# A change to a kernel

A Trainium2 kernel in raw Bass. Each change is traced through the code before it is run; then its result is given, and at the end why.

## The inputs

From the reference program:

~~~python
D_MODEL = 1024
BATCH = 1
SEQ = 256
DEPTH = 1
HEAD_DIM = 64
DSA_GROUPS = ((128, 1), (512, 4), (2048, 16))
DSA_HEADS_PER_GROUP = 4
DSA_HEADS = DSA_HEADS_PER_GROUP * len(DSA_GROUPS)
MOBA_HEADS = 8
MOBA_BLOCK = 256
MOBA_TOPK = 3
MOBA_Q_CHUNK = 64
D_FF = ((8 * D_MODEL // 3 + 127) // 128) * 128
DSA_WIDTH = DSA_HEADS * HEAD_DIM
MOBA_WIDTH = MOBA_HEADS * HEAD_DIM
DSA_OUT = DSA_HEADS_PER_GROUP * HEAD_DIM
IN_WIDTH = 3 * DSA_WIDTH + 3 * MOBA_WIDTH + 2 * D_MODEL
EPS = 1e-6
NEG = -1e30
f32 = jnp.float32
DEPTH_2 = 2
N_Q_A = 16
N_KV_A = 2
GROUP_A = N_Q_A // N_KV_A
WINDOW = 128
BLOCK = 128
N_H_B = 16
ROT_DIM = HEAD_DIM // 4
ROPE_THETA = 500000.0
D_FF_2 = -(-8 * D_MODEL // (3 * 256)) * 256
N_MIXERS = 2
N_A = (DEPTH_2 + 1) // 2
N_B = DEPTH_2 // 2
QKV_A = (N_Q_A + 2 * N_KV_A) * HEAD_DIM
QKV_B = 3 * N_H_B * HEAD_DIM
_drawn_inputs = setup_inputs
def setup_inputs(seed=0):
    out = dict(first_inputs(seed))
    for name, value in second_inputs(seed + 1).items():
        if name != "x":
            out[name + "_2"] = value
    return out
def setup_inputs(seed=0):
    import zlib
    import numpy as np
    out = dict(_drawn_inputs(seed))
    spreads = {}
    factors = {'norm_ffn1': 5.695,
     'norm_mix': 6.612,
     'norm_ffn2': 7.26,
     'norm_final': 2.768,
     'ada_b_2': 3.764,
     'norm1_g_2': 4.204,
     'q_norm_a_2': 8.0,
     'k_norm_a_2': 8.0,
     'sinks_a_2': 32.297,
     'norm2_g_2': 6.08}
    for name, (base, spread) in spreads.items():
        noise = np.random.default_rng([zlib.crc32(name.encode()), seed]).standard_normal(out[name].shape)
        drawn = base * np.exp(spread * noise) if base else spread * noise
        out[name] = __import__('jax').numpy.asarray(drawn.astype(out[name].dtype))
    for name, factor in factors.items():
        out[name] = (out[name] * factor).astype(out[name].dtype)
    return out
~~~

## The kernel

This version passes the check below. Parts that the changes do not touch are left out, as marked.

~~~python
from contextlib import ExitStack
import numpy as np
import concourse.bass as bass
from concourse import mybir
F32 = mybir.dt.float32
F32R = mybir.dt.float32r
I32 = mybir.dt.int32
ALU = mybir.AluOpType
ACT = mybir.ActivationFunctionType
AX = mybir.AxisListType
P = 128
T = 256
# ... lines 13 to 24 left out
SEG = 384
# ... lines 26 to 44 left out
    slot, before, count = [], [], []
# ... lines 46 to 138 left out
def program(nc, inp, out):
    with ExitStack() as ctx:
# ... lines 141 to 173 left out
        soft = overlay("soft", 46 * T, [P, 3, 3, SEG])
        probT = overlay("probT", 46 * T + 9 * SEG, [P, 3, SEG])
        z_buf = overlay("z_buf", 46 * T, [P, 4, 2, SEG])
        sp_buf = overlay("sp_buf", 46 * T + 8 * SEG, [P, 2, 2, SEG])
# ... lines 178 to 332 left out
        def _(act):
# ... lines 334 to 488 left out
            def attention(k, jobs):
                a = A[k]
                def exps(j):
# ... lines 492 to 495 left out
                    if joint:
                        act.activation(soft[:, b, 0:n, 0:P], soft[:, b, 0:n, 0:P], ACT.Exp, bias=stat[:, b, 4:5],
                                       scale=0.125, accum_out=stat[:, b, 8:9])
                        act.activation(soft[:, b, 0:n, P:SEG], soft[:, b, 0:n, P:SEG], ACT.Exp, bias=stat[:, b, 6:7],
                                       scale=0.125, accum_out=stat[:, b, 10:11]).then_inc(a["exp"], 1)
                        return
                    for s in range(n):
                        act.activation(soft[:, b, s, 0:P], soft[:, b, s, 0:P], ACT.Exp, bias=stat[:, b, 4 + s:5 + s],
                                       scale=0.125, accum_out=stat[:, b, 8 + s:9 + s])
                        i = act.activation(soft[:, b, s, P:SEG], soft[:, b, s, P:SEG], ACT.Exp,
# ... lines 506 to 530 left out
            def stick():
                act.preload_act_table_set("natural_log_exp_and_others")
                def log_sum(j):
# ... lines 534 to 536 left out
                    act.activation(sp_buf[:, j % 2], z_buf[:, j % 4], ACT.Abs).then_inc(S["abs"], 1)
                    act.wait_ge(S["abs"], j + 1)
                    act.activation(sp_buf[:, j % 2], sp_buf[:, j % 2], ACT.Exp, scale=-1.0).then_inc(S["e"], 1)
                    act.wait_ge(S["e"], j + 1)
                    act.activation(sp_buf[:, j % 2], sp_buf[:, j % 2], ACT.Ln, bias=1.0).then_inc(S["ln"], 1)
# ... lines 542 to 762 left out
        def _(dve):
# ... lines 764 to 770 left out
            def ada(n):
# ... lines 772 to 774 left out
                if k == 0:
                    if q >= 2:
                        dve.wait_ge(mod_ps, 2 * (q - 1))
                    V.tensor_scalar(acc, ada_raw[:, n % ADA_SLOTS, :], cond[:, 0:1], None, ALU.mult) \
                        .then_inc(ada_used, 1)
                else:
                    dve.wait_ge(ada_used, n)
                    V.scalar_tensor_tensor(acc, ada_raw[:, n % ADA_SLOTS, :], cond[:, k:k + 1], acc, ALU.mult,
                                           ALU.add).then_inc(ada_used, 1)
            def mod_job(q, h):
# ... lines 785 to 787 left out
                if kind in GATE:
                    i = GATE.index(kind)
                    dve.wait_ge(gate_in[i], 16 * (layer + 1))
                    V.tensor_tensor(gate[:, i, half(h)], gate[:, i, half(h)], ps[:, 3, :], ALU.add) \
# ... lines 792 to 794 left out
                V.tensor_reduce(mod[:, layer, part], ps[:, 3, :].rearrange("p (t n) -> p t n", t=4), AX.X, ALU.add) \
# ... lines 796 to 798 left out
                V.tensor_tensor(mod[:, layer, part], mod[:, layer, part], bias, ALU.add).then_inc(mod_bias, 1)
                if kind in SCALE and h == 1:
                    which = SCALE.index(kind)
                    dve.wait_ge(mod_bias, 8 * layer + 4 * which + 4)
                    V.scalar_tensor_tensor(mod_g[:, layer, which, :], mod[:, layer, 8 * kind:8 * kind + 8], 1.0,
                                           vec_t[:, 32 + 8 * layer + 16 * which:40 + 8 * layer + 16 * which], ALU.add,
                                           ALU.mult).then_inc(modg_done, 1)
            def add_to_x(stage, t, h, factor=None, gated=None):
# ... lines 807 to 812 left out
                if gated is not None:
                    i, count = gated
                    V.tensor_tensor(xn[:, t, half(h)], src, gate[:, i, half(h)], ALU.mult).then_inc(x_mul, 1)
                    dve.wait_ge(x_mul, 4 * count + 2 * t + h + 1)
                    V.tensor_tensor(dst, dst, xn[:, t, half(h)], ALU.add).then_inc(x_new, 1)
                elif factor is not None:
                    V.scalar_tensor_tensor(dst, src, factor, dst, ALU.mult, ALU.add).then_inc(x_new, 1)
                else:
                    V.tensor_tensor(dst, dst, src, ALU.add).then_inc(x_new, 1)
            def norm_rstd(n, t):
# ... lines 823 to 828 left out
                for h in range(2):
                    if n == 3:
                        if t == 0 and h == 0:
                            dve.wait_ge(final_in, 16)
                        V.scalar_tensor_tensor(x[:, t, half(h)], x[:, t, half(h)], rstd[:, i:i + 1],
                                               final_g[:, half(h)], ALU.mult, ALU.mult).then_inc(x_final, 1)
                    else:
                        V.tensor_scalar(xn[:, t, half(h)], x[:, t, half(h)], rstd[:, i:i + 1], None, ALU.mult) \
# ... lines 837 to 841 left out
            def norm_mul(n, t, h):
                gain, shift = shifted[n]
                dve.wait_ge(tx_done, TX_BASE[n] + 2 * t + h + 1)
                for c in range(4 * h, 4 * h + 4):
                    V.tensor_scalar(xn[:, t, c * P:(c + 1) * P], turned_x(t, h, c), gain[:, c:c + 1], shift[:, c:c + 1],
                                    ALU.mult, ALU.add).then_inc(h_mod, 1)
# ... lines 848 to 852 left out
            def norm_lo(n, t, h):
# ... lines 854 to 858 left out
                for c in range(4 * h, 4 * h + 4):
                    V.scalar_tensor_tensor(h_lo_t[:, c, tok(t)], turned_x(t, h, c), vec_t[:, 8 * n + c:8 * n + c + 1],
                                           h_hi_t[:, c, tok(t)].bitcast(F32), ALU.mult, ALU.subtract) \
                        .then_inc(h_lo, 1)
            def ffn(f, n, then, factor=None, gated=None):
                late = f < 2
                def hidden(p, t):
# ... lines 866 to 874 left out
                    if late:
                        V.scalar_tensor_tensor(hid[:, p % 2, t, :], up, rstd[:, i:i + 1], silu_g[:, t, :],
                                               ALU.mult, ALU.mult).then_inc(hid_done, 1)
                    else:
                        V.tensor_tensor(hid[:, p % 2, t, :], silu_g[:, t, :], up, ALU.mult).then_inc(hid_done, 1)
# ... lines 880 to 904 left out
                def add(t):
# ... lines 906 to 939 left out
                add(0)
# ... lines 941 to 957 left out
                add(1)
# ... lines 959 to 988 left out
            def attention(k, jobs):
                a = A[k]
                def front(j):
# ... lines 992 to 995 left out
                    for s in range(n):
                        i = V.scalar_tensor_tensor(soft[:, b, s, :], dist(segs[s][6]), segs[s][7],
                                                   ps[:, SCORES + s, 0:SEG],
                                                   ALU.mult, ALU.add)
                    i.then_inc(a["moved"], 1)
                    dve.wait_ge(a["moved"], j + 1)
                    if joint:
                        V.tensor_reduce(stat[:, b, 0:1], soft[:, b, 0:n, 0:P], AX.XY, ALU.max)
                        V.tensor_reduce(stat[:, b, 2:3], soft[:, b, 0:n, P:SEG], AX.XY, ALU.max).then_inc(a["max"], 1)
                        dve.wait_ge(a["max"], j + 1)
                        V.tensor_scalar(stat[:, b, 4:7:2], stat[:, b, 0:3:2], -0.125, None, ALU.mult) \
                            .then_inc(a["nmax"], 1)
                        return
                    V.tensor_reduce(stat[:, b, 0:2], soft[:, b, 0:2, 0:P], AX.X, ALU.max)
                    V.tensor_reduce(stat[:, b, 2:4], soft[:, b, 0:2, P:SEG], AX.X, ALU.max).then_inc(a["max"], 1)
                    dve.wait_ge(a["max"], j + 1)
                    V.tensor_scalar(stat[:, b, 4:8], stat[:, b, 0:4], -0.125, None, ALU.mult).then_inc(a["nmax"], 1)
                def back(j):
# ... lines 1014 to 1019 left out
                    if joint:
                        V.tensor_scalar(soft[:, b, 0:n, 0:P], soft[:, b, 0:n, 0:P], stat[:, b, 0:1], None, ALU.mult)
                        V.tensor_scalar(soft[:, b, 0:n, P:SEG], soft[:, b, 0:n, P:SEG], stat[:, b, 2:3], None,
                                        ALU.mult).then_inc(a["probs"], 1)
                        return
                    for s in range(n):
                        V.tensor_scalar(soft[:, b, s, 0:P], soft[:, b, s, 0:P], stat[:, b, s:s + 1], None, ALU.mult)
                        i = V.tensor_scalar(soft[:, b, s, P:SEG], soft[:, b, s, P:SEG], stat[:, b, 2 + s:3 + s], None,
                                            ALU.mult)
                    i.then_inc(a["probs"], 1)
                return front, back
            def merge():
                def gated(b, first, bank, s):
                    g = qkv[:, first + 2 * b:first + 2 * b + 2, :]
                    V.tensor_tensor(g, g, ps[:, bank + b, :].rearrange("p (c n) -> p c n", c=2), ALU.mult) \
# ... lines 1035 to 1047 left out
                for b in range(4):
# ... lines 1049 to 1055 left out
                    V.tensor_tensor(qkv[:, 30 + 2 * b:32 + 2 * b, :], qkv[:, 30 + 2 * b:32 + 2 * b, :],
                                    qkv[:, 38 + 2 * b:40 + 2 * b, :], ALU.add).then_inc(merge_m, 1)
# ... lines 1058 to 1061 left out
            def angles():
# ... lines 1063 to 1076 left out
                V.tensor_scalar(rope[:, 2, 0, :], inv, rope[:, 5, 0, 0:1], None, ALU.mult)
                chain(V.tensor_scalar(rope[:, 2, 1, :], inv, rope[:, 5, 1, 0:1], None, ALU.mult))
                chain(V.tensor_scalar(rope[:, 3, :], rope[:, 2, :], float(1.0 / TWO_PI), magic, ALU.mult, ALU.add))
                chain(V.tensor_scalar(rope[:, 5, :], rope[:, 3, :], -magic, None, ALU.add))
                chain(V.scalar_tensor_tensor(rope[:, 2, :], rope[:, 5, :], -c1, rope[:, 2, :], ALU.mult, ALU.add))
                V.scalar_tensor_tensor(rope[:, 4, :], rope[:, 5, :], -c2, rope[:, 2, :], ALU.mult, ALU.add) \
                    .then_inc(rope_s, 1)
                dve.wait_ge(rope_s, 1)
                V.scalar_tensor_tensor(rope[:, 2, :], rope[:, 5, :], -c3, rope[:, 4, :], ALU.mult, ALU.add) \
# ... lines 1086 to 1089 left out
                V.tensor_scalar(rope[:, 5, :], rope[:, 3, :], -1.0, None, ALU.mult).then_inc(rope_s, 1)
# ... lines 1091 to 1093 left out
                chain(V.tensor_scalar(rope[:, 4, :], rope[:, 2, :], -1.0, float(np.pi / 2), ALU.mult, ALU.add))
            def gqa():
                u0, v0 = BASE["qkv_a"], BASE["wo_a"]
                spins = [0]
                def spin(tile, heads, t):
# ... lines 1099 to 1102 left out
                    V.tensor_tensor(rot[:, 0, 0:heads, :], tile[:, :, 0:16], cos, ALU.mult)
                    V.tensor_tensor(rot[:, 1, 0:heads, 0:8], tile[:, :, 8:16], sin[0], ALU.mult)
                    V.tensor_tensor(rot[:, 1, 0:heads, 8:16], tile[:, :, 0:8], sin[1], ALU.mult).then_inc(G["spun"], 1)
                    dve.wait_ge(G["spun"], k + 1)
                    return V.tensor_tensor(tile[:, :, 0:16], rot[:, 0, 0:heads, :], rot[:, 1, 0:heads, :], ALU.add)
                def sums(e):
                    t, o = PREPS[e]
                    dve.wait_ge(G["square"], e + 1)
                    if o is None:
                        V.tensor_reduce(qk_sum[:, t, 16:18], qk_sq[:, t, 0:2, :], AX.X, ALU.add).then_inc(G["sum"], 1)
                    else:
                        V.tensor_reduce(qk_sum[:, t, 8 * o:8 * o + 8], qk_sq[:, o], AX.X, ALU.add) \
                            .then_inc(G["sum"], 1)
                def keys(e):
# ... lines 1117 to 1119 left out
                    for kv in range(2):
                        i = V.scalar_tensor_tensor(k_tok[:, t, 2 * kv, :], ps[:, 3 * t, kv * HD:(kv + 1) * HD],
                                                   qk_root[:, t, 16 + kv:17 + kv], qk_gain[:, 1, :], ALU.mult, ALU.mult)
# ... lines 1123 to 1127 left out
                def queries(e):
# ... lines 1129 to 1131 left out
                    V.tensor_tensor(q_tok[:, t, heads, :], ps[:, 1 + 3 * t + o, :].rearrange("p (h d) -> p h d", h=8),
                                    qk_gain[:, 0:1, :].broadcast_to([P, 8, HD]), ALU.mult).then_inc(G["gained"], 1)
                    dve.wait_ge(G["gained"], e + 1)
                    spin(q_tok[:, t, heads, :], 8, t).then_inc(G["tok"], 1)
                def scales(e):
# ... lines 1137 to 1139 left out
                    V.tensor_scalar(q_scale[:, t, heads], qk_root[:, t, heads], -0.125, None, ALU.mult) \
                        .then_inc(G["scaled"], 1)
                def front(i):
# ... lines 1143 to 1147 left out
                    mask = dist(0)[:, 0:P] if t == 0 else dist(0)[:, P:SEG]
                    for s in range(2):
                        h = 2 * (m - m % 2) + m % 2 + 2 * s
                        k = V.tensor_tensor_reduce(soft_a[:, i % 4, s, 0:n], ps[:, 6 + i % 2, s * n:(s + 1) * n], mask,
                                                   q_scale[:, t, h:h + 1], sinks_neg[:, h:h + 1], ALU.add, ALU.min,
                                                   top_neg[:, t, h:h + 1])
                    k.then_inc(G["front"], 1)
                    if i % 2 == 1:
                        quad = slice(4 * (m // 2), 4 * (m // 2) + 4)
                        dve.wait_ge(G["front"], i + 1)
                        V.tensor_tensor(below[:, t, quad], sinks[:, quad], top_neg[:, t, quad], ALU.add) \
                            .then_inc(G["below"], 1)
                def normalise(k):
# ... lines 1161 to 1165 left out
                    V.tensor_tensor(sink_e[:, t, quad], sink_e[:, t, quad], pv[:, :, HD], ALU.add).then_inc(G["den"], 1)
# ... lines 1167 to 1169 left out
                    V.tensor_tensor(y_tok[:, t, quad, :], pv[:, :, 0:HD],
                                    sink_e[:, t, quad].unsqueeze(2).broadcast_to([P, 4, HD]), ALU.mult) \
                        .then_inc(G["y"], 1)
                def y_lo(k):
                    t, o = k // 2, k % 2
                    dve.wait_ge(h_hi, H_BASE["y2"] + k + 1)
                    V.tensor_tensor(h_lo_t[:, 4 * o:4 * o + 4, tok(t)], ps[:, 0, :].rearrange("p (m n) -> p m n", m=4),
                                    h_hi_t[:, 4 * o:4 * o + 4, tok(t)].bitcast(F32), ALU.subtract).then_inc(h_lo, 1)
                V.memset(v_one[:, :, :, HD:HD + 1], 1.0).then_inc(G["ones"], 1)
                norm_rstd(3, 1)
                sums(0)
                norm_rstd(4, 1)
                lo(u0 + 4)
                norm_mul(4, 1, 0)
                norm_mul(4, 1, 1)
                dve.wait_ge(rope_a, 4)
                keys(0)
                norm_sub(4, 1, 0)
                norm_sub(4, 1, 1)
                sums(1)
                queries(1)
                sums(2)
                scales(1)
                queries(2)
                sums(3)
                scales(2)
                front(0)
                front(1)
                keys(3)
                front(2)
                front(3)
                lo(v0)
                front(4)
                front(5)
                queries(4)
                normalise(0)
                sums(4)
                lo(v0 + 1)
                normalise(1)
                front(6)
                front(7)
                scales(4)
                y_lo(0)
                sums(5)
                front(8)
                normalise(2)
                front(9)
                scales(5)
                queries(5)
                front(10)
                front(11)
                lo(v0 + 2)
                front(12)
                front(13)
                normalise(3)
                front(14)
                y_lo(1)
                normalise(4)
                front(15)
                lo(v0 + 3)
                lo(v0 + 4)
                dve.wait_ge(mod_read, 2 * GATE[0] + 2)
                dve.wait_ge(modg_done, 2)
                add_to_x("wo_a", 0, 0, None, (0, 0))
                normalise(5)
                add_to_x("wo_a", 0, 1, None, (0, 0))
                y_lo(2)
                normalise(6)
                norm_rstd(5, 0)
                lo(v0 + 5)
                normalise(7)
                norm_mul(5, 0, 0)
                y_lo(3)
                norm_mul(5, 0, 1)
                norm_sub(5, 0, 0)
                norm_sub(5, 0, 1)
                lo(v0 + 6)
                add_to_x("wo_a", 1, 0, None, (0, 0))
                add_to_x("wo_a", 1, 1, None, (0, 0))
                lo(v0 + 7)
# ... lines 1250 to 1255 stand in the diff
                    for s in range(2):
                        i = V.scalar_tensor_tensor(z_buf[:, j % 4, s, :], ps[:, 1 + s, 0:SEG], 0.125, mask,
                                                   ALU.mult, ALU.add)
                    i.then_inc(S["zm"], 1)
                def softplus(j):
                    dve.wait_ge(S["ln"], j + 1)
                    V.scalar_tensor_tensor(sp_buf[:, j % 2], z_buf[:, j % 4], 0.0, sp_buf[:, j % 2],
                                           ALU.max, ALU.add).then_inc(S["sp"], 1)
                def exponent(j):
                    dve.wait_ge(S["c"], j + 1)
                    V.tensor_tensor(z_buf[:, j % 4], z_buf[:, j % 4], ps[:, 3:5, 0:SEG], ALU.subtract) \
                        .then_inc(S["ex"], 1)
                def step(t):
                    if 0 <= t - 2 < 8:
                        exponent(t - 2)
                    if 0 <= t - 1 < 8:
                        softplus(t - 1)
                    if t < 8:
                        masked(t)
                for n in range(12):
                    u = BASE["qkv_b"] + n
                    if n in STICK_AFTER:
                        step(STICK_AFTER.index(n))
                    lo(u + AHEAD)
                for t in range(len(STICK_AFTER), 11):
                    step(t)
                    split_lo("y3", lambda c: qkv[:, c, :], 8, range(5) if t == 8 else (t - 4,) if t > 8 else ())
                split_lo("y3", lambda c: qkv[:, c, :], 8, (7,))
            dve.wait_ge(vec_loaded, 16)
            norm_lo(0, 0, 0)
            for c in range(4):
                if c < 3:
                    dve.wait_ge(first_hi, c + 1)
                else:
                    dve.wait_ge(hi_ready, 1)
                cols = slice(c * 512, (c + 1) * 512)
                V.tensor_tensor(w_lo[0][:, cols], raw[0][:, cols], w_hi[0][:, cols].bitcast(F32), ALU.subtract) \
                    .then_inc(first_lo if c < 3 else lo_ready, 1)
            norm_lo(0, 1, 0)
            norm_lo(0, 0, 1)
            lo(1)
            norm_lo(0, 1, 1)
            lo(2)
            norm_rstd(0, 0)
            norm_rstd(0, 1)
            lo(3)
            dve.wait_ge(cond_ready, 1)
            ffn(0, 0, 1, factor=0.5)
            norm_lo(1, 1, 0)
            norm_lo(1, 1, 1)
            dve.wait_ge(dist_in, 16)
            front, back = attention(0, attention_jobs_1())
            for n in range(23):
                t = n - DSA_FIRST
                if 1 <= t <= 8:
                    back(t - 1)
                if 0 <= t < 8:
                    front(t)
                if n == 22:
                    split_lo("y1", lambda c: qkv[:, c if c < 2 else 16 + c, :], 6)
                lo(BASE["w_in"] + n + AHEAD)
            merge()
            rows_then("w_out", 2)
            ffn(1, 2, 4, factor=0.5)
            dve.wait_ge(sinks_in, 48)
            V.tensor_scalar(sinks_neg[:, :], sinks[:, :], -1.0, None, ALU.mult)
            dve.wait_ge(mask2_in, 16)
            gqa()
            ffn(2, 5, 6, gated=(1, 1))
            norm_lo(6, 1, 0)
            norm_lo(6, 1, 1)
            stick()
            rows_then("wo_b", 7, gated=(0, 2))
            ffn(3, 7, None, gated=(1, 3))
        @block.tensor
        def _(pe):
            TE = nc.tensor
            def three(dst, slot, cols, x_hi, x_lo, start, last):
                wh, wl = w_hi[slot][:, cols], w_lo[slot][:, cols]
                TE.matmul(dst, wh, x_hi, start=start, stop=False, skip_group_check=True)
# ... lines 1336 to 1534 left out
            def attention(k, jobs):
# ... lines 1536 to 1545 left out
                def turn(j):
# ... lines 1547 to 1549 left out
                    for s in range(len(jobs[j][1])):
                        for blk in range(3):
                            m = TE.transpose(ps[:, TURNED + s, blk * P:(blk + 1) * P],
                                             soft[:, b, s, blk * P:(blk + 1) * P], ident)
# ... lines 1554 to 1741 left out
            def stick():
# ... lines 1743 to 1752 left out
                def c(j):
                    pe.wait_ge(S["sp"], j + 1)
                    wait(pe, S["ex"], j)
                    for s in range(2):
                        sp0, sp1 = sp_buf[:, j % 2, s, 0:T], sp_buf[:, j % 2, s, T:SEG]
# ... lines 1758 to 1875 left out
~~~

## The check

Each version is built for the chip and then run in the instruction-level simulator with its race detector on. The run must end, and the outputs must be finite and agree with the reference within bounds. A version can fail by a data race, a semaphore race, a deadlock, NaN or inf, wrong values, a read of memory that it has not written, or a refusal by the build. The simulator fills memory that was never written with NaN and refuses most reads of bytes that still belong to an earlier tile.

## Change 1, to the kernel above

~~~diff
--- before.py
+++ after.py
@@ -1250,6 +1250,7 @@
                 norm_rstd(5, 1)
             def stick():
                 mask = dist(1)
+                V.tensor_tensor_scan(sp_buf[:, 0, 0, 0:T], sp_buf[:, 0, 0, 0:T], sp_buf[:, 0, 0, 0:T], 0.0, ALU.mult, ALU.add)
                 def masked(j):
                     dve.wait_ge(S["z"], j + 1)
                     wait(dve, S["pv"], j - 3)
~~~

### Trace

1. The diff has one hunk. At the top of the vector engine's `stick()`, after `mask = dist(1)`, it adds `V.tensor_tensor_scan` with `sp_buf[:, 0, 0, 0:T]` as output and both inputs, initial 0.0, ops mult and add. It touches 256 fp32 columns of SBUF. It touches no PSUM bank, has no increment, and adds no wait.

2. Bytes. `sp_buf` starts at `46 * T + 8 * SEG` = 11776 + 3072 = 14848, so the scan covers elements 14848 to 15103. `soft = overlay("soft", 46 * T, [P, 3, 3, SEG])` covers 11776 to 15231. Its piece b=2, s=2 starts at 11776 + 8·384 = 14848. The scan therefore lands on `soft[:, 2, 2, 0:256]`. `probT` starts at 15232 and `z_buf` ends at 14847, so neither overlaps. The space used does not grow.

3. Are the bytes written before the read? The first attention writes `soft[:, b, s, :]` in full for every s in `range(n)`. Piece s=2 needs a job with n = 3 at b = 2. Non-joint jobs reduce `soft[:, b, 0:2, ...]`, so n is 2 there. There are 8 jobs. DSA has 12 heads and MoBA has 8, which makes 20 segments, and 4 jobs of three plus 4 of two give 20. If b is j % 3, any run of four joint jobs visits b = 2. The job list and the line that sets b are left out. The printed shapes support a written piece without proving it.

4. Can the scan overflow? With state s and element a, each step gives a·s + a. After `back(j)`, the piece holds exponentials times the factor in `stat`. With the row maximum subtracted, these are softmax probabilities between 0 and 1, so s grows by at most 1 per element and stays at or below 256. Trip 0 gives a0, trip 1 gives a1·a0 + a1, and trip 255 is at most 256. The result is finite if `soft` was the last occupant. A left-out overlay of `gqa()` holding values well above 1 would make the product grow. The printed overlay lines name only `soft` and `probT` as earlier owners near these bytes, so this remains a residual risk.

5. Does the scan race with earlier accesses? The tensor engine reads `soft` in `TE.transpose(... soft[:, b, s, ...])` during the first attention. The vector queue then passes `merge()`, `ffn(1, ...)`, `gqa()` and `ffn(2, ...)`. For example, `norm_mul` waits on `tx_done`, produced by later work of the in-order tensor queue; the Trainium skill's PSUM page says matmuls complete in program order. ACT's `exps` write is followed by the vector engine's own multiply in `back`. Its wait is left out, but that multiply already needs it. The printed producers are ordered before the scan.

6. Does it race with the next writer? ACT writes `act.activation(sp_buf[:, j % 2], z_buf[:, j % 4], ACT.Abs)`, and j = 0 hits these bytes. It reads `z_buf[:, 0]`, which `masked(0)` writes with `i.then_inc(S["zm"], 1)` on its last instruction. The waits in `log_sum` are left out, but the Abs needs that data. The scan precedes `masked(0)` on the vector queue. The Trainium skill's vector page says a next op does not start until the pipe empties, while warning that this does not make a read-after-write safe. Here the scan's write is followed by many vector ops, including `masked(0)`'s two, before the signal. The hazard closes through `zm`.

7. Do stale values reach a result? At j = 0 the Abs overwrites `sp_buf[:, 0]` for both s and all SEG columns. Exp, Ln and `softplus(0)` follow, and the tensor engine waits on `S["sp"]` before reading `sp_buf`. At j = 2 the slot is overwritten again, and j = 6 is its last turn. The scan's output is dead.

8. Is the instruction legal? Both inputs share one start partition, so the two-input quadrant hazard cannot arise. It is SBUF only, with equal shapes and an immediate initial. Output and inputs overlap exactly. A scan uses both read streams for its two tensors, so the partial-overlap problem of the single-source 2-port mode does not arise. The neighbours are the preceding `norm_lo(6, 1, 1)` on `h_lo_t` and a later `masked(0)` on `z_buf`. Neither shares bytes with the scan on the printed lines.

9. Semaphores. No count changes, so no wait in `stick()` shifts and no cycle arises.

10. Weighing. The riskiest new access is the read of the old contents of element 14848 onward. It is supported by the `soft` overlay and its full-row write in `front`, with softmax values keeping the scan finite. The new write is closed by the `zm` signal and the full Abs overwrite. The remaining risk is a hidden occupant with large values, or an unwritten piece. The forecast is a pass.

Verdict before the run: it passes the check (chance of passing: 69 in 100).

### Result

The version read memory that it had not written, or went out of bounds.

~~~text
RuntimeError: Attempt to read data for sbuf tensor sp_buf_54 (id: 37) accessed memory that's potentially conflicting with
  - xn_67 (line 172, 
~~~

## Trying a fix

The message, cut after "line 172, ", refuses a read through `sp_buf_54` (id 37) of bytes that `xn_67` may still own; it gives line 172 for `xn_67`. In `stick()` the added scan reads `sp_buf[:, 0, 0, 0:T]` before anything has written it as `sp_buf`: the first writer is ACT's Abs for j = 0, which needs `masked(0)`. Step 2 looked only at `soft`, yet `add_to_x` and `norm_rstd` write `xn` afterwards. A repair that keeps this read where it stands has to write these 256 columns as `sp_buf` and finish that write before the scan. A memset does this; zeros keep the scan finite. Scanning after Abs would damage live data. The read-after-write needs a wait, and `G["ones"]`, raised once in `gqa()` on printed lines, can count it.

~~~diff
--- before.py
+++ after.py
@@ -1251,4 +1251,6 @@
             def stick():
                 mask = dist(1)
+                V.memset(sp_buf[:, 0, 0, 0:T], 0.0).then_inc(G["ones"], 1)
+                dve.wait_ge(G["ones"], 2)
                 V.tensor_tensor_scan(sp_buf[:, 0, 0, 0:T], sp_buf[:, 0, 0, 0:T], sp_buf[:, 0, 0, 0:T], 0.0, ALU.mult, ALU.add)
                 def masked(j):
~~~

The memset makes the columns `sp_buf` data, and the wait for 2 orders it before the scan, which then yields zeros. `masked(0)` still signals `zm` before Abs overwrites them. The second increment follows the first on one queue, so earlier waits for 1 stay safe. Two risks rest on left-out lines: another user of `G["ones"]`, and a reader of `xn` not finished by `norm_lo(6, 1, 1)`, whose likely wait on `h_hi` covers the transposes. A pass is likely. Chance of passing: 85 in 100.

The patched version passed the check.

The run confirms the cure, though not on a chip: the memset and its wait give the scan defined data. Given up is reading the old contents; the scan now yields zeros, still unused. That no left-out line raises `G["ones"]` was a guess. "Step 2 looked only at `soft`" is false: it also checked `probT` and `z_buf`. "Scanning after Abs would damage live data" holds only from a turn's Abs to the tensor engine's reads of that turn in `c(j)`.

## Why change 1 failed

The rule is the check's own: it "refuses most reads of bytes that still belong to an earlier tile". Before the change, the first printed access to these columns as `sp_buf` was the output of Abs, a write.

On a chip the read would return old bytes, and Abs overwrites the result before use. On the printed lines only the checker objects (not run). Whether every reader of `xn` has finished before the scan's write rests on left-out waits.

The trace in hindsight. Step 3 went wrong. It asked "Are the bytes written before the read?" and answered with writes made under the name `soft`. The test was who wrote them last and under which name. Step 2 had already found that the bytes were shared with another overlay, which was reason enough to look for a write through `sp_buf` itself.

Step 4 argued that the leftovers were finite softmax values, which does not matter once the read is refused. It did allow for a hidden later occupant, but as a risk of large values, not of a refusal. Step 10 rested its forecast on steps 3 and 4 and falls with them. No step considered `xn`, though `add_to_x` and `norm_mul` write it in `gqa()`, between the first attention and `stick()`. Step 5 therefore checked accesses to `soft` alone.

Step 6 spoke of "many vector ops" before the signal; the printed lines guarantee only the two of `masked(0)`, the second carrying the increment. The offsets 14848, 15103 and 15232 recount correctly.

The patched version leaves the scan where it stood and puts the missing write in front of it.

To carry over. When an added instruction reads an overlay buffer, find the write through that same name that comes before it, and see that no overlapping name has written those bytes since. A write through an overlapping name does not satisfy this check, even if the result is discarded.
